# A change to a kernel

A Trainium2 kernel in Tile. Each change is traced through the code before it is run; then its result is given, and at the end why.

## The inputs

From the reference program:

~~~python
D_MODEL = 1024
BATCH = 1
SEQ = 1024
DEPTH = 1
DEC_BATCH = 1
DEC_SEQ = 256
PAST_LEN = 128
GRID_W = 64
GDN_HEADS = 4
GDN_DK = 128
GDN_DV = 128
CONV_K = 5
CHUNK = 64
ATT_HEADS = 4
ATT_KV_HEADS = 2
ATT_HD = 128
ATT_GROUP = ATT_HEADS // ATT_KV_HEADS
Q_BLOCK = 128
ROPE_THETA = 10000.0
D_FF = 4 * D_MODEL
EPS = 1e-6
GDN_QK = GDN_HEADS * GDN_DK
GDN_VW = GDN_HEADS * GDN_DV
GDN_CONV_W = 2 * GDN_QK + GDN_VW
ATT_Q = ATT_HEADS * ATT_HD
ATT_KV = ATT_KV_HEADS * ATT_HD
MIX_WIDTH = GDN_VW + ATT_Q
IN_SIZES = (GDN_CONV_W, GDN_VW, GDN_HEADS, GDN_HEADS, GDN_HEADS, GDN_HEADS, ATT_Q, ATT_KV, ATT_KV)
IN_WIDTH = sum(IN_SIZES)
kernel_name = "hybrid_bidir_gdn_axial_gqa_encoder"
_drawn_inputs = setup_inputs
def setup_inputs(seed: int = 0) -> dict:
    key = jax.random.key(seed)
    ks = jax.random.split(key, 20)
    f32 = jnp.float32
    def gain(k, shape):
        return 1.0 + 0.1 * jax.random.normal(k, shape, f32)
    dt = jnp.exp(jax.random.uniform(ks[6], (DEPTH, 2, GDN_HEADS), f32, math.log(0.001), math.log(0.1)))
    dt_bias = dt + jnp.log(-jnp.expm1(-dt))
    A_log = jnp.log(jax.random.uniform(ks[7], (DEPTH, 2, GDN_HEADS), f32, 1.0, 16.0))
    return {
        "x_prompt": jax.random.normal(ks[0], (BATCH, SEQ, D_MODEL), f32),
        "x_sample": jax.random.normal(ks[1], (DEC_BATCH, DEC_SEQ, D_MODEL), f32),
        "norm_mix_pre": gain(ks[2], (DEPTH, D_MODEL)),
        "w_in": jax.random.normal(ks[3], (DEPTH, D_MODEL, IN_WIDTH), f32) * D_MODEL ** -0.5,
        "conv_w": jax.random.normal(ks[4], (DEPTH, CONV_K, GDN_CONV_W), f32) * CONV_K ** -0.5,
        "A_log_f": A_log[:, 0],
        "A_log_b": A_log[:, 1],
        "dt_bias_f": dt_bias[:, 0],
        "dt_bias_b": dt_bias[:, 1],
        "gdn_norm_w": gain(ks[8], (DEPTH, GDN_DV)),
        "q_norm_w": gain(ks[9], (DEPTH, ATT_HD)),
        "k_norm_w": gain(ks[10], (DEPTH, ATT_HD)),
        "w_out": jax.random.normal(ks[11], (DEPTH, MIX_WIDTH, D_MODEL), f32) * MIX_WIDTH ** -0.5,
        "norm_mix_post": gain(ks[12], (DEPTH, D_MODEL)),
        "norm_mlp_pre": gain(ks[13], (DEPTH, D_MODEL)),
        "w_up": jax.random.normal(ks[14], (DEPTH, D_MODEL, D_FF), f32) * D_MODEL ** -0.5,
        "w_down": jax.random.normal(ks[15], (DEPTH, D_FF, D_MODEL), f32) * D_FF ** -0.5,
        "norm_mlp_post": gain(ks[16], (DEPTH, D_MODEL)),
    }
def setup_inputs(seed=0):
    import zlib
    import numpy as np
    out = dict(_drawn_inputs(seed))
    spreads = {}
    factors = {'q_norm_w': 3.855, 'k_norm_w': 3.766}
    for name, (base, spread) in spreads.items():
        noise = np.random.default_rng([zlib.crc32(name.encode()), seed]).standard_normal(out[name].shape)
        drawn = base * np.exp(spread * noise) if base else spread * noise
        out[name] = __import__('jax').numpy.asarray(drawn.astype(out[name].dtype))
    for name, factor in factors.items():
        out[name] = (out[name] * factor).astype(out[name].dtype)
    return out
~~~

## The kernel

This version passes the check below. Parts that the changes do not touch are left out, as marked.

~~~python
import math
from contextlib import ExitStack
import numpy as np
import concourse.bass as bass
import concourse.tile as tile
from concourse import mybir
F32 = mybir.dt.float32
F32R = mybir.dt.float32r
BF16 = mybir.dt.bfloat16
I32 = mybir.dt.int32
AF = mybir.ActivationFunctionType
ALU = mybir.AluOpType
AX = mybir.AxisListType
PSUM = bass.MemoryType.PSUM
DRAM = bass.MemoryType.DRAM
DM = 1024
NT = 10
TOK = 1280
NPR = 8
H = 4
KD = 8
FF = 4096
EPS = 1e-6
MAGIC = float(0x5F3759DF)
SEQS = ((0, 8), (8, 2))
Q = 2
LA = 15
VP = 2
NPB = 2
WI = 11
UT = 8
ORDER = (
    "K0 K0 K0 K0 E0 E0 E0 E0 K1 E0 K1 S0 K1 K1 L0 E1 E1 V0 V0 E1 E1 L0 E1 K2 K2 K2 K2 E2 E2 E2 V1 E2 E2 "
    "V1 S1 K3 S2 K3 K3 L1 L1 V2 K3 L2 V2 V3 V3 E3 L2 a0 a0 E3 E3 a4 E3 E3 a4 S3 L3 a5 L3 a5 a6 a6 a1 a1 "
    "a2 a2 a3 a3 a7 a7"
)
def consts():
    idx = np.arange(128)
    ident = np.eye(128, dtype=np.float32)
    lt = (idx[:, None] < idx[None, :]).astype(np.float32)
    le = (idx[:, None] <= idx[None, :]).astype(np.float32)
    cst = np.concatenate([ident, lt, lt.T, le, le.T], axis=1)
    t = np.arange(1024)
    inv = 10000.0 ** (-np.arange(32, dtype=np.float64) / 32)
    row = inv[:, None] * (t // 64)[None, :]
    col = inv[:, None] * (t % 64)[None, :]
    cos = np.concatenate([np.cos(row)] * 2 + [np.cos(col)] * 2)
    sin = np.concatenate([-np.sin(row), np.sin(row), -np.sin(col), np.sin(col)])
    rope = np.stack([cos, sin], axis=1).astype(np.float32)
    return np.ascontiguousarray(cst), np.ascontiguousarray(rope)
def build(ctx, tc, I, O):
    nc = tc.nc
    V, S, G, T, SP = nc.vector, nc.scalar, nc.gpsimd, nc.tensor, nc.sync
    def pool(name, bufs=1, side=None, space=None):
        kw = {}
        if side:
            kw["side"] = side
        if space is not None:
            kw["space"] = space
        return tc.tile_pool(name=name, bufs=bufs, **kw)
    def f32(ap):
        return ap.bitcast(F32)
    def split(hi, lo, src, heng=None, leng=None):
        (S.copy if heng is None else heng)(hi, src)
        (V if leng is None else leng).tensor_tensor(lo, src, f32(hi), ALU.subtract)
    def rsqrt(p, out, ss, n, inv_n, tag, x_out=None):
        x = x_out if x_out is not None else p.tile([128, n], F32, tag=f"{tag}x", name=f"{tag}x")
        xh = p.tile([128, n], F32, tag=f"{tag}h", name=f"{tag}h")
        y = p.tile([128, n], F32, tag=f"{tag}y", name=f"{tag}y")
        t = p.tile([128, n], F32, tag=f"{tag}t", name=f"{tag}t")
# ... lines 71 to 74 left out
        for i in range(3):
            if n == 1:
                V.scalar_tensor_tensor(t, y, xh, y, ALU.mult, ALU.mult)
            else:
                V.tensor_tensor(t, y, y, ALU.mult)
                V.tensor_tensor(t, t, xh, ALU.mult)
            V.scalar_tensor_tensor(out if i == 2 else y, t, 1.5, y, ALU.add, ALU.mult)
    const = ctx.enter_context(pool("const"))
    gcs = ExitStack()
    gc = gcs.enter_context(pool("gc", side="right"))
    ps = ctx.enter_context(pool("ps", space=PSUM))
    pst = ExitStack()
    ps2 = [pst.enter_context(pool("ps2", space=PSUM))]
    dr = ctx.enter_context(pool("dr", space=DRAM))
    eps = const.tile([128, 1], F32, name="eps")
    G.memset(eps, EPS)
    z_d = dr.tile([TOK, 512], F32, name="z_d")
    aqkv_d = [dr.tile([128, TOK], F32, name=f"aqkv{j}_d") for j in range(6)]
    arot_d = [dr.tile([128, TOK], F32, name=f"arot{j}_d") for j in range(8)]
    scale = 128.0 ** -0.5
    og_d = dr.tile([TOK, 512], F32, name="og_d")
    vis_d = [dr.tile([128, NT, 9, 128], F32, name=f"vis{h}_d") for h in range(H)]
    oT_d = dr.tile([128, NT, 4, 128], F32, name="oT_d")
    x1_d = dr.tile([TOK, DM], F32, name="x1_d")
    def mm_tile(name="mm"):
        return ps.tile([128, 512], F32, tag="mm", name=name, bufs=3)
    def b_tile(tag, bufs, own=None):
        def get(name=None):
            return (own or ps2[0]).tile([128, 512], F32, tag=tag, name=name or tag, bufs=bufs)
        return get
    tr_tile = b_tile("tr", 2, ps)
    tq_tile = b_tile("tq", 1)
    iv_tile = b_tile("iv", 1)
    at_tile = b_tile("at", 1)
    ch_tile = b_tile("ch", 2)
    po_tile = b_tile("po", 1)
    pd_tile = b_tile("pd", 3)
    def x_rows(t):
        return I["x_prompt"][t * 128:(t + 1) * 128] if t < NPR else I["x_sample"][(t - NPR) * 128:(t - NPR + 1) * 128]
    def y_rows(t):
        return O["y_prompt"][t * 128:(t + 1) * 128] if t < NPR else O["y_sample"][(t - NPR) * 128:(t - NPR + 1) * 128]
    tstack = ExitStack()
    tp_ = tstack.enter_context(pool("tp"))
    hstack = ExitStack()
    hp = hstack.enter_context(pool("hp"))
    h_hi = hp.tile([128, KD, TOK], F32R, name="h_hi")
    h_lo = hp.tile([128, KD, TOK], F32R, name="h_lo")
    gates = gc.tile([128, NT, 16], F32, name="gates")
# ... lines 123 to 126 left out
    def x_load(t):
        x = xs.tile([128, DM], F32, tag="x", name="x", bufs=3)
        SP.dma_start(out=x, in_=x_rows(t))
        return x
    x = x_load(0)
    ident = const.tile([128, 128], F32, name="ident")
    SP.dma_start(out=ident, in_=I["c_cst"][:, 0:128])
    wpre = xs.tile([128, DM], F32, name="wpre")
    SP.dma_start(out=wpre, in_=I["norm_mix_pre"].partition_broadcast(128))
    def to_T(p, xn, d_hi, d_lo, t):
        for g in range(2):
            tp = tr_tile("xt")
            for k in range(4):
                T.transpose(tp[:, k * 128:(k + 1) * 128], xn[:, (g * 4 + k) * 128:(g * 4 + k + 1) * 128], ident)
            src = tp.rearrange("p (k c) -> p k c", k=4)
            hi = d_hi[:, g * 4:g * 4 + 4, t * 128:(t + 1) * 128]
            lo = d_lo[:, g * 4:g * 4 + 4, t * 128:(t + 1) * 128]
            split(hi, lo, src)
    def x_proc(t, x):
        junk = xs.tile([128, DM], F32, tag="junk", name="junk", bufs=1)
        ss = xs.tile([128, 1], F32, tag="ss", name="ss", bufs=3)
        S.activation(junk, x, AF.Square, accum_out=ss)
        rs = xs.tile([128, 1], F32, tag="rs", name="rs", bufs=3)
        rsqrt(xs, rs, ss, 1, 1.0 / DM, "n0")
        xn = xs.tile([128, DM], F32, tag="xn", name="xn", bufs=2)
        V.scalar_tensor_tensor(xn, x, rs, wpre, ALU.mult, ALU.mult)
        to_T(xs, xn, h_hi, h_lo, t)
    w_in = I["w_in"]
    def load_block(segs):
        wts = []
        for k in range(KD):
            raw = xp.tile([128, 512], F32, tag="wraw", name="wraw", bufs=4)
# ... lines 159 to 162 left out
            whi = xp.tile([128, 512], F32R, tag="whi", name="whi", bufs=8)
            wlo = xp.tile([128, 512], F32R, tag="wlo", name="wlo", bufs=8)
# ... lines 165 to 167 left out
    def nat_mm(t, wts):
        tk = slice(t * 128, (t + 1) * 128)
        pm = mm_tile("pn")
        for k in range(KD):
            whi, wlo = wts[k]
            T.matmul(pm, lhsT=h_hi[:, k, tk], rhs=whi, start=(k == 0), stop=False)
            T.matmul(pm, lhsT=h_hi[:, k, tk], rhs=wlo, start=False, stop=False)
            T.matmul(pm, lhsT=h_lo[:, k, tk], rhs=whi, start=False, stop=(k == KD - 1))
        return pm
    def nat_z(t, wts):
        tk = slice(t * 128, (t + 1) * 128)
        pm = nat_mm(t, wts)
        th = xp.tile([128, 512], F32, tag="th", name="th", bufs=2)
        S.activation(th, pm, AF.Tanh, scale=0.5)
        zs = xp.tile([128, 4, 128], F32, tag="zs", name="zs", bufs=2)
        V.scalar_tensor_tensor(zs.rearrange("p a b -> p (a b)"), th, 1.0, pm, ALU.add, ALU.mult)
        G.tensor_tensor(zs, zs, gw[:, None, :].to_broadcast([128, 4, 128]), ALU.mult)
        SP.dma_start(out=z_d[tk], in_=zs.rearrange("p a b -> p (a b)"))
    x_proc(0, x)
    wz = load_block([(1536, 512)])
    gw = gc.tile([128, 128], F32, name="gw")
    SP.dma_start(out=gw, in_=I["gdn_norm_w"].partition_broadcast(128))
# ... lines 190 to 194 left out
    incl = gc.tile([128, 2, 128], F32, name="incl")
    SP.dma_start(out=incl, in_=I["c_cst"][:, 384:640].rearrange("p (a b) -> p a b", a=2))
    m_le, m_ge = incl[:, 0], incl[:, 1]
    strict = gc.tile([128, 2, 128], F32R, name="strict")
    G.dma_start(out=strict, in_=I["c_cst"][:, 128:384].rearrange("p (a b) -> p a b", a=2))
    r_lt, r_gt = strict[:, 0], strict[:, 1]
    m_lt, m_gt = f32(r_lt), f32(r_gt)
    identr = gc.tile([128, 128], F32R, name="identr")
    V.tensor_copy(identr, ident)
    nmask = gc.tile([128, 2, 128], F32R, name="nmask")
    V.tensor_scalar(nmask, f32(strict), -1e30, None, ALU.mult)
    ones1 = gc.tile([128, 1], F32, name="ones1")
    G.memset(ones1, 1.0)
    ssa = gc.tile([128, 6, NT], F32, name="ssa")
    rsa = const.tile([128, 6, NT], F32, name="rsa")
    nsa = const.tile([128, 4, NT], F32, name="nsa")
    nw = gc.tile([128, 2, 2], F32, name="nw")
    rows = xp.tile([60, 128], F32, name="rows")
    SP.dma_start(out=rows, in_=I["conv_w"].rearrange("k (c p) -> (k c) p", p=128))
    nrow = xp.tile([2, 2, 128], F32, name="nrow")
    for i, nm in enumerate(("q_norm_w", "k_norm_w")):
        SP.dma_start(out=nrow[i:i + 1, 0], in_=I[nm][None, :])
# ... lines 217 to 224 left out
    cw = gc.tile([128, 5, 12], F32, name="cw")
    V.tensor_scalar(cw.rearrange("p k c -> p (k c)"), pw[:, 0:60], 0.5, None, ALU.mult)
    gw_raw = xp.tile([128, KD, 16], F32, name="gw_raw")
    SP.dma_start(out=gw_raw, in_=w_in[:, 2048:2064].rearrange("(k p) c -> p k c", p=128))
    gw2 = xp.tile([128, KD, 32], F32R, name="gw2")
    split(gw2[:, :, 0:16], gw2[:, :, 16:32], gw_raw)
    for t0, n in ((0, 512), (512, 512), (1024, 256)):
# ... lines 232 to 236 left out
        gT = xp.tile([32, 512], F32, tag="gT", name="gT", bufs=2)
# ... lines 238 to 242 left out
        pv = pt[:, :m * 32].rearrange("p (j c) -> p j c", j=m)
        tmp = xp.tile([128, 4, 16], F32, tag="gtmp", name="gtmp", bufs=2)
# ... lines 245 to 251 left out
    ab = gt.tile([128, 2, 8], F32, name="ab")
    for i, nm in enumerate(("A_log_f", "A_log_b", "dt_bias_f", "dt_bias_b")):
        SP.dma_start(out=ab[:, i // 2, (i % 2) * 4:(i % 2) * 4 + 4], in_=I[nm].partition_broadcast(128))
    na = gt.tile([128, 8], F32, name="na")
    S.activation(na, ab[:, 0], AF.Exp)
    V.tensor_scalar(na, na, -1.0, None, ALU.mult)
    NG = NT * 8
    beta = gc.tile([128, NT, 8], F32, name="beta")
    gg = gt.tile([128, NT, 8], F32, name="gg")
    gtmp = gt.tile([128, 4, NT, 8], F32, name="gtmp2")
# ... lines 262 to 281 left out
    gr = gc.tile([128, 2, NT, 8], F32R, name="gr")
    split(gr[:, 0], gr[:, 1], gg)
    ones = gt.tile([128, 128], F32, name="ones")
    G.memset(ones, 1.0)
    cum = gc.tile([128, 3, NT, 8], F32, name="cum")
    pc = tr_tile("pc")[:, 0:240].rearrange("p (a t c) -> p a t c", a=3, t=NT)
    for d in range(2):
        gd = gg[:, :, 4 * d:4 * d + 4]
# ... lines 290 to 292 left out
    negc = gc.tile([128, NT, 8], F32, name="negc")
    V.tensor_scalar(negc, cum[:, 0], -1.0, None, ALU.mult)
    gts.close()
    gp = gst.enter_context(pool("gp", side="right"))
    rqa = gc.tile([128, H, NT], F32, name="rqa")
    sca = gc.tile([128, H, NT, 2], F32, name="sca")
    X64 = gp.tile([128, NT, 64], F32, name="X64")
    G.memset(X64, 0.0)
    def col(t):
        return slice(t * 128 + (2 if t >= NPR else 0), t * 128 + (2 if t >= NPR else 0) + 128)
    def proj_T(c, dst, segs):
        wts = []
        for g in range(2):
            raw = tp_.tile([128, 4, 128], F32, tag="wraw", name="wraw", bufs=2)
            SP.dma_start(out=raw, in_=w_in[g * 512:(g + 1) * 512, c:c + 128].rearrange("(k p) c -> p k c", p=128))
            whi = tp_.tile([128, 4, 128], F32R, tag="whi", name="whi", bufs=3)
            wlo = tp_.tile([128, 4, 128], F32R, tag="wlo", name="wlo", bufs=3)
            split(whi, wlo, raw)
            wts.append((whi, wlo))
        for t0, n, c0 in segs:
            pm = mm_tile("pt")
            for k in range(KD):
                whi, wlo = (w[:, k % 4] for w in wts[k // 4])
                T.matmul(pm[:, :n], lhsT=whi, rhs=h_hi[:, k, t0:t0 + n], start=(k == 0), stop=False)
                T.matmul(pm[:, :n], lhsT=whi, rhs=h_lo[:, k, t0:t0 + n], start=False, stop=False)
                T.matmul(pm[:, :n], lhsT=wlo, rhs=h_hi[:, k, t0:t0 + n], start=False, stop=(k == KD - 1))
            S.copy(dst[:, c0:c0 + n], pm[:, :n])
    def sum_sq(p, tp, n, ss):
        for j in range(n):
            junk = p.tile([128, 128], BF16, tag="gj", name="gj", bufs=1)
            S.activation(junk, tp[:, j * 128:(j + 1) * 128], AF.Square, accum_out=ss[:, j:j + 1])
    att = {}
    def att_proj(j):
        if not att:
            rope = gp.tile([128, 2, 1282], F32, tag="qk", name="rope", bufs=2)[:, :, 0:1024]
            SP.dma_start(out=rope, in_=I["c_rope"])
            att[0] = rope
        rope = att[0]
        c = (2064 + j * 128, 2576 + (j - 4) * 128, 2832 + (j - 6) * 128)[max(0, j - 2) // 2]
        raw = tp_.tile([128, TOK], F32, tag="cp", name="araw", bufs=2)
        proj_T(c, raw, ((0, 512, 0), (512, 512, 512), (1024, 256, 1024)))
        if j < 6:
            SP.dma_start(out=aqkv_d[j], in_=raw)
            xw = tp_.tile([128, TOK], F32, tag="cy", name="axw", bufs=1)
            for b in range(4):
                SP.dma_start(out=xw[b * 32:b * 32 + 32], in_=aqkv_d[j][(b ^ 1) * 32:(b ^ 1) * 32 + 32])
        yield
        for t0 in range(0, NT, 4):
            n = min(4, NT - t0)
            tp = at_tile("at")
            for i in range(n):
                T.transpose(tp[:, i * 128:(i + 1) * 128], raw[:, (t0 + i) * 128:(t0 + i + 1) * 128], ident)
            if j < 6:
                sum_sq(gp, tp, n, ssa[:, j, t0:t0 + n])
            else:
                cs = slice(t0 * 128, (t0 + n) * 128)
                vn = gp.tile([128, 512], F32, tag="kn", name="avn", bufs=3)[:, :n * 128]
                S.copy(vn, tp[:, :n * 128])
                SP.dma_start(out=arot_d[j][:, cs], in_=vn)
        if j >= 6:
            return
        rs = rsa[:, j]
        rsqrt(gp, rs, ssa[:, j], NT, 1.0 / 128, "na")
        w = nw[:, j // 4]
        for c0, n in ((0, 1024), (1024, 256)):
            cs = slice(c0, c0 + n)
            V.scalar_tensor_tensor(raw[:, cs], raw[:, cs], w[:, 0:1], rope[:, 0, :n], ALU.mult, ALU.mult)
            V.scalar_tensor_tensor(xw[:, cs], xw[:, cs], w[:, 1:2], rope[:, 1, :n], ALU.mult, ALU.mult)
        G.tensor_tensor(raw, raw, xw, ALU.add)
        if j >= 4:
            for t0 in range(0, NT, 4):
                n = min(4, NT - t0)
                pr = at_tile("prk")
                for i in range(n):
                    T.matmul(pr[:, i * 128:(i + 1) * 128], lhsT=rs[:, t0 + i:t0 + i + 1].to_broadcast([128, 128]), rhs=ident,
                             start=True, stop=True)
                cs = slice(t0 * 128, (t0 + n) * 128)
                V.tensor_tensor(raw[:, cs], raw[:, cs], pr[:, :n * 128], ALU.mult)
        else:
            V.tensor_scalar(rs, rs, scale, None, ALU.mult)
            V.tensor_scalar(nsa[:, j], rs, -1.0, None, ALU.mult)
        SP.dma_start(out=arot_d[j], in_=raw)
    def conv_proj(ct, dst):
        cp = tp_.tile([128, 1286], F32, tag="cp", name="cp", bufs=2)
        for c0 in (0, 1026, 1284):
            G.memset(cp[:, c0:c0 + 2], 0.0)
        proj_T(ct * 128, cp, ((0, 512, 2), (512, 512, 514), (1024, 256, 1028)))
        yield
        y = tp_.tile([128, 1282], F32, tag="cy", name="cy", bufs=1)
        S.activation(y, cp[:, 0:1282], AF.Copy, scale=cw[:, 0, ct:ct + 1])
        S.activation(dst, cp[:, 4:1286], AF.Copy, scale=cw[:, 4, ct:ct + 1])
        for i in range(1, 4):
            V.scalar_tensor_tensor(y, cp[:, i:i + 1282], cw[:, i, ct:ct + 1], y, ALU.mult, ALU.add)
        G.tensor_tensor(y, y, dst, ALU.add)
        S.activation(dst, y, AF.Tanh)
        V.scalar_tensor_tensor(dst, dst, 1.0, y, ALU.add, ALU.mult)
    qks, irks, Cs, Rms = {}, {}, {}, {}
    def gdn_qk(h):
        qk = gp.tile([128, 2, 1282], F32, tag="qk", name="qk", bufs=2)
        qks[h] = qk
        yield from conv_proj(4 + h, qk[:, 1])
        ssq = gp.tile([128, 2, NT], F32, tag="ssq", name="ssq", bufs=2)
        for t0 in range(0, NT, 4):
            n = min(4, NT - t0)
            tp = tq_tile("kt")
            for j in range(n):
                T.transpose(tp[:, j * 128:(j + 1) * 128], qk[:, 1, col(t0 + j)], ident)
            sum_sq(gp, tp, n, ssq[:, 1, t0:t0 + n])
            for d in range(2):
                kn = gp.tile([128, 4, 128], F32, tag="kn", name="kn", bufs=3)
                for j in range(n):
                    S.activation(kn[:, j], tp[:, j * 128:(j + 1) * 128], AF.Copy,
                                 scale=cum[:, 1, t0 + j, 4 * d + h:4 * d + h + 1])
                SP.dma_start(out=vis_d[h][:, t0:t0 + n, 6 - 4 * d], in_=kn[:, :n])
        yield
        yield from conv_proj(h, qk[:, 0])
        for t0 in range(0, NT, 4):
            n = min(4, NT - t0)
            tp = tq_tile("qt")
            for j in range(n):
                T.transpose(tp[:, j * 128:(j + 1) * 128], qk[:, 0, col(t0 + j)], ident)
            sum_sq(gp, tp, n, ssq[:, 0, t0:t0 + n])
        for a in range(2):
            SP.dma_start(out=vis_d[h][:, 0:NPR, 3 + a], in_=qk[:, a, 0:1024].rearrange("p (t c) -> p t c", c=128))
            SP.dma_start(out=vis_d[h][:, NPR:, 3 + a], in_=qk[:, a, 1026:1282].rearrange("p (t c) -> p t c", c=128))
        xq = gp.tile([128, 2, NT], F32, tag="xq", name="xq", bufs=2)
        rqk = gp.tile([128, 2, NT], F32, tag="rqk", name="rqk", bufs=2)
        fl = lambda a: a.rearrange("p c t -> p (c t)")
        rsqrt(gp, fl(rqk), fl(ssq), 2 * NT, 1.0, "ng", x_out=fl(xq))
        rq = rqa[:, h]
        V.tensor_scalar(rq, rqk[:, 0], 128.0 ** -0.5, None, ALU.mult)
        irk = gp.tile([128, NT], F32, tag="irk", name="irk", bufs=2)
        V.tensor_tensor(irk, xq[:, 1], rqk[:, 1], ALU.mult)
        rk2 = gp.tile([128, NT], F32, tag="rk2", name="rk2", bufs=2)
        V.tensor_tensor(rk2, rqk[:, 1], rqk[:, 1], ALU.mult)
        sc = sca[:, h]
        for d in range(2):
            V.tensor_tensor(sc[:, :, d], beta[:, :, 4 * d + h], rk2, ALU.mult)
        irks[h] = irk
    def gdn_v(h):
        vT = gp.tile([128, 1282], F32, tag="vT", name="vT", bufs=1)
        yield from conv_proj(8 + h, vT)
        irk = irks[h]
        for t0 in range(0, NT, 4):
            n = min(4, NT - t0)
            tp = tq_tile("vt")
            for j in range(n):
                T.transpose(tp[:, j * 128:(j + 1) * 128], vT[:, col(t0 + j)], ident)
            vn = gp.tile([128, 4, 128], F32, tag="kn", name="vn", bufs=3)
            for j in range(n):
                S.activation(vn[:, j], tp[:, j * 128:(j + 1) * 128], AF.Copy, scale=irk[:, t0 + j:t0 + j + 1])
            SP.dma_start(out=vis_d[h][:, t0:t0 + n, 5], in_=vn[:, :n])
    def gdn_e(h):
        qk, sc = qks[h], sca[:, h]
        C = gp.tile([128, NT, 2, 128], F32, tag="C", name="C", bufs=2)
        for t0, n in ((0, 2), (2, 2), (4, 2), (6, 2), (8, 2)):
            E = gp.tile([128, 2, 2, 128], F32, tag="E", name="E", bufs=2)
            pe = tr_tile("pe").rearrange("p (d j c) -> p d j c", d=2, j=2)
            for d in range(2):
                T.matmul(pe[:, d], lhsT=identr, rhs=nmask[:, 1 - d:2 - d].to_broadcast([128, 2, 128]), start=True, stop=False)
                R = gp.tile([128, 2, 2, 128], F32R, tag="ER", name="ER", bufs=1)
                (G if d == 0 else V).tensor_tensor(
                    R, incl[:, d][:, None, None, :].to_broadcast([128, 2, 2, 128]),
                    f32(gr[:, :, t0:t0 + 2, 4 * d + h])[:, :, :, None].to_broadcast([128, 2, 2, 128]), ALU.mult)
# ... lines 457 to 459 left out
            A = gp.tile([128, 2, 2, 128], F32, tag="A", name="A", bufs=1)
            for j in range(n):
                t = t0 + j
                pk = tr_tile("pk")
                T.matmul(pk[:, 0:256], lhsT=qk[:, 1, col(t)], rhs=qk[:, :, col(t)], start=True, stop=True)
                V.tensor_tensor(A[:, j], E[:, :, j], pk[:, None, 0:128].to_broadcast([128, 2, 128]), ALU.mult)
                for d in range(2):
                    V.scalar_tensor_tensor(C[:, t, d], pk[:, 128:256], sc[:, t, d:d + 1], E[:, d, j], ALU.mult, ALU.mult)
            SP.dma_start(out=vis_d[h][:, t0:t0 + n, 0], in_=A[:, :, 1])
            SP.dma_start(out=vis_d[h][:, t0:t0 + n, 7], in_=A[:, :, 0])
            if t0 < 8:
                yield
        Cs[h] = C
    def gdn_sub(h):
        C = Cs[h]
        Cc = gp.tile([128, 2, NT, 32], F32, tag="Cc", name="Cc", bufs=1)
        for b in range(4):
            bs = slice(32 * b, 32 * b + 32)
            S.mul(Cc[bs], C[bs, :, :, bs].rearrange("p t d c -> p d t c"), -1.0)
        Ct = gp.tile([128, NT, 32], F32, tag="Ct", name="Ct", bufs=1)
        V.transpose(Ct.rearrange("p t c -> p (t c)"), Cc[:, 0].rearrange("p t c -> p (t c)"))
        c_d = dr.tile([128, 2, NT, 32], F32, tag="c_d", name="c_d", bufs=2)
        SP.dma_start(out=c_d[:, 0], in_=Ct)
        SP.dma_start(out=c_d[:, 1], in_=Cc[:, 1])
        Rm = gp.tile([80, 32, 32], F32, tag="Rm", name="Rm", bufs=2)
        for b in range(4):
            SP.dma_start(out=Rm[20 * b:20 * b + 20], in_=c_d[32 * b:32 * b + 32].rearrange("j d t i -> (d t) j i"))
        G.memset(Rm.rearrange("p a b -> p (a b)")[:, 0:1024:33], 1.0)
        for p in range(31, 0, -1):
            n = 32 - p
            prod = gp.tile([80, 256], F32, tag="prod", name="prod", bufs=2)
            pv = prod[:, :p * n].rearrange("q (j c) -> q j c", j=p)
            V.tensor_tensor(pv, Rm[:, p, 0:p][:, :, None].to_broadcast([80, p, n]), Rm[:, p:p + 1, p:].to_broadcast([80, p, n]), ALU.mult)
            V.tensor_tensor(Rm[:, 0:p, p:], Rm[:, 0:p, p:], pv, ALU.add)
            G.memset(Rm[:, p, 0:p], 0.0)
        Rms[h] = Rm
        yield
    def gdn_lev(h):
        C, Rm = Cs[h], Rms[h]
        r_d = dr.tile([80, 32, 32], F32, tag="r_d", name="r_d", bufs=2)
        SP.dma_start(out=r_d, in_=Rm)
        Rc = gp.tile([128, 2, NT, 32], F32, tag="Rc", name="Rc", bufs=1)
        for b in range(4):
            bs = slice(32 * b, 32 * b + 32)
            SP.dma_start(out=Rc[bs].rearrange("j d t i -> j (d t) i"), in_=r_d[20 * b:20 * b + 20].rearrange("n j i -> j n i"))
        Rt = gp.tile([128, 2, NT, 32], F32, tag="Rt", name="Rt", bufs=1)
        fl4 = lambda a: a.rearrange("p d t c -> p (d t c)")
# ... lines 507 to 509 left out
        def blk(b, n=32):
            return slice(n * b, n * b + n)
        SD = (((0, 1), (2, 3)), ((1, 0), (3, 2)))
        ph = iv_tile("ph")[:, 0:320].rearrange("p (t c) -> p t c", t=NT)
        for t in range(NT):
            for d in range(2):
                for s, e in SD[d]:
                    T.matmul(ph[blk(e), t], lhsT=C[blk(s), t, d, blk(e)], rhs=Xc[d][blk(s), t], start=True, stop=True)
        Hs = gp.tile([128, NT, 32], F32, tag="Hs", name="Hs", bufs=1)
        S.copy(Hs, ph)
        py = iv_tile("py")[:, 0:320].rearrange("p (t c) -> p t c", t=NT)
        for t in range(NT):
            for d in range(2):
                for s, e in SD[d]:
                    T.matmul(py[blk(s), t], lhsT=Hs[blk(e), t], rhs=Yc[d][blk(e), t], start=True, stop=True)
        px = iv_tile("px")[:, 0:320].rearrange("p (t c) -> p t c", t=NT)
        for t in range(NT):
            for d in range(2):
# ... lines 528 to 539 left out
        H2 = gp.tile([128, NT, 64], F32, tag="H2", name="H2", bufs=1)
        for t0 in (0, 5):
# ... lines 542 to 547 left out
        for t0 in (0, 5):
# ... lines 549 to 555 left out
        SP.dma_start(out=vis_d[h][:, :, 1], in_=C[:, :, 1])
        SP.dma_start(out=vis_d[h][:, :, 8], in_=C[:, :, 0])
    FN = dict(K=gdn_qk, V=gdn_v, E=gdn_e, S=gdn_sub, L=gdn_lev, a=att_proj)
# ... lines 559 to 567 left out
    gp = gst.enter_context(pool("gs", side="right"))
    def vis_load(h, i, ts):
        both = []
        for d in range(2):
            vis = gp.tile([128, 6, 128], F32, tag="vis", name="vis", bufs=10)
            src = vis_d[h][:, ts[d], 3 - 3 * d:9 - 3 * d]
            for a, b in ((0, 6),) if i else ((2, 6),) if d == 0 else ((0, 3), (5, 6)):
                SP.dma_start(out=vis[:, a:b], in_=src[:, a:b])
            both.append(vis)
        return both
# ... lines 578 to 580 left out
    def load_rot(j, c0, n, hi, lo, leng):
        x = ap.tile([128, 512], F32, tag="ax", name="ax", bufs=3)[:, :n]
        SP.dma_start(out=x, in_=arot_d[j][:, c0:c0 + n])
        split(hi, lo, x, leng=leng)
    def load_k(kv):
        hi = ap.tile([128, TOK], F32R, tag="k_hi", name="k_hi", bufs=2)
        lo = ap.tile([128, TOK], F32R, tag="k_lo", name="k_lo", bufs=2)
        for c0, n in ((0, 512), (512, 512), (1024, 256)):
            load_rot(4 + kv, c0, n, hi[:, c0:c0 + n], lo[:, c0:c0 + n], V)
        return hi, lo
    def load_v(kv):
        hi = ap.tile([128, NT, 128], F32R, tag="v_hi", name="v_hi", bufs=2)
        lo = ap.tile([128, NT, 128], F32R, tag="v_lo", name="v_lo", bufs=2)
        fl = lambda a: a.rearrange("p t c -> p (t c)")
        for c0, n in ((0, 512), (512, 512), (1024, 256)):
            load_rot(6 + kv, c0, n, fl(hi)[:, c0:c0 + n], fl(lo)[:, c0:c0 + n], V)
        return hi, lo
    def s_tile():
        return ps.tile([128, 512], F32, tag="mm", name="ps_s", bufs=3)
    def p_slots():
        while True:
            for tag, n in (("wraw", 2), ("whi", 3), ("wlo", 3)):
                for _ in range(n):
                    yield tp_.tile([128, 512], F32, tag=tag, name="P", bufs=n)
            for _ in range(NPB):
                yield ap.tile([128, 512], F32, tag="P", name="P", bufs=NPB)
            for tag, n in (("cp", 2), ("cy", 1)):
                for _ in range(n):
                    x = tp_.tile([128, 2, 512], F32, tag=tag, name="P", bufs=n)
                    yield x[:, 0]
                    yield x[:, 1]
    P_slots = p_slots()
    def att_S(k, qc, j, t0, n, q0, q):
# ... lines 614 to 618 left out
        mx = ap.tile([128, 2], F32, tag="mx", name="mx", bufs=4)
        sm = ap.tile([128, 2], F32, tag="sm", name="sm", bufs=4)
# ... lines 621 to 641 left out
    def att_PV(v, t0, n, c, Ps, po):
        v_hi, v_lo = v
        w = len(Ps) * 128
        tp = tr_tile("ptr")
        for i, Pt in enumerate(Ps):
            T.transpose(tp[:, i * 128:(i + 1) * 128], Pt[c // 4][:, c % 4 * 128:c % 4 * 128 + 128], ident)
        p_hi = ap.tile([128, 512], F32R, tag="p_hi", name="p_hi", bufs=3)
        p_lo = ap.tile([128, 512], F32R, tag="p_lo", name="p_lo", bufs=3)
        split(p_hi[:, :w], p_lo[:, :w], tp[:, :w])
        T.matmul(po[:, :w], lhsT=v_hi[:, t0 + c], rhs=p_hi[:, :w], start=(c == 0), stop=False)
        T.matmul(po[:, :w], lhsT=v_hi[:, t0 + c], rhs=p_lo[:, :w], start=False, stop=False)
        T.matmul(po[:, :w], lhsT=v_lo[:, t0 + c], rhs=p_hi[:, :w], start=False, stop=(c == n - 1))
    groups = [(kv, g, t0, n, q0) for kv in range(2) for g in range(2) for t0, n in SEQS for q0 in range(t0, t0 + n, 4)]
    NGR = len(groups)
    ks, vs_, qcs, pend = {}, {}, {}, {}
    def load_q(i):
        kv, g, t0, n, q0 = groups[i]
        w = min(4, n) * 128
        hi = ap.tile([128, 512], F32R, tag="q_hi", name="q_hi", bufs=3)
        lo = ap.tile([128, 512], F32R, tag="q_lo", name="q_lo", bufs=3)
        load_rot(2 * kv + g, q0 * 128, w, hi[:, :w], lo[:, :w], G)
        qcs[i] = (hi, lo)
    def all_S():
        for i, (kv, g, t0, n, q0) in enumerate(groups):
            pend[i] = []
            for q in range(q0, q0 + min(4, n)):
                pend[i].append(att_S(ks[kv], qcs[i], 2 * kv + g, t0, n, q0, q))
                yield
    stream = all_S()
    def open_S(i):
        return sum(len(x) for j, p in pend.items() if j >= i for x in p)
    def need_S(i):
        while i < NGR and len(pend.get(i, ())) < min(4, groups[i][3]):
            next(stream)
# ... lines 676 to 682 left out
    oa = gp.tile([128, NT, H, 128], F32, name="oa")
    seen = {}
    state = {}
    def step(h, q, i, ts, n):
# ... lines 687 to 695 left out
        if i:
# ... lines 697 to 701 left out
            o1 = gp.tile([128, 2, 128], F32, tag="o1", name="o1", bufs=3)
            for d in range(2):
                hd = 4 * d + h
                r = gp.tile([128, 128], F32, tag="r", name="r", bufs=4)
# ... lines 706 to 711 left out
        vt = gp.tile([128, 2, 128], F32, tag="vt", name="vt", bufs=3)
# ... lines 713 to 715 left out
        if not last:
            for d in range(2):
                T.matmul(p3[:, d], lhsT=vs[d][2], rhs=vt[:, d], start=True, stop=True)
            Sn = gp.tile([128, 2, 128], F32, tag="St", name="St", bufs=10)
# ... lines 720 to 741 left out
    def finish(ts):
        zt = gp.tile([128, 2, H, 128], F32, tag="zt", name="zt", bufs=2)
        so = gp.tile([128, 2, H], F32, tag="so", name="so", bufs=2)
        for i, t in enumerate(ts):
            SP.dma_start(out=zt[:, i], in_=z_d[t * 128:(t + 1) * 128].rearrange("p (h c) -> p h c", h=H))
            for h in range(H):
                junk = gp.tile([128, 128], BF16, tag="gj", name="gj", bufs=1)
                S.activation(junk, oa[:, t, h], AF.Square, scale=rqa[:, h, t:t + 1], accum_out=so[:, i, h:h + 1])
        ro = gp.tile([128, 2, H], F32, tag="ro", name="ro", bufs=2)
# ... lines 751 to 758 left out
        for q, (t0, n) in enumerate(SEQS):
# ... lines 760 to 770 left out
    wraw = [wo.tile([128, DM], F32, tag="wo_lo", name=f"wo_raw{k}", bufs=KD + 1) for k in range(KD)]
    for k in range(KD):
        SP.dma_start(out=wraw[k], in_=I["w_out"][k * 128:(k + 1) * 128])
    def convert_w():
        for k in range(KD):
            whi = wo.tile([128, DM], F32R, name=f"wo_hi{k}")
            wlo = wo.tile([128, DM], F32R, tag="wo_lo", name=f"wo_lo{k}", bufs=KD + 1)
            split(whi, wlo, wraw[k])
            wts.append((whi, wlo))
            yield
    wcv = convert_w()
    def out_prep(t):
        tk = slice(t * 128, (t + 1) * 128)
        o_hi = wo.tile([128, 8, 128], F32R, tag="o_hi", name="o_hi", bufs=2)
        o_lo = wo.tile([128, 8, 128], F32R, tag="o_lo", name="o_lo", bufs=2)
        og = wo.tile([128, 512], F32, tag="og", name="og", bufs=1)
        SP.dma_start(out=og, in_=og_d[tk])
        tp = ch_tile("otr")
# ... lines 789 to 791 left out
        oa_t = wo.tile([128, 4, 128], F32, tag="oat", name="oa_t", bufs=1)
        SP.dma_start(out=oa_t, in_=oT_d[:, t])
        split(o_hi[:, 4:8], o_lo[:, 4:8], oa_t)
        return o_hi, o_lo
    wpo = wo.tile([128, DM], F32, name="wpo")
    SP.dma_start(out=wpo, in_=I["norm_mix_post"].partition_broadcast(128))
    def out_mm(t, o_hi, o_lo, p):
        ss = p.tile([128, 3], F32, tag="ss", name="ss", bufs=2)
        mix = p.tile([128, DM], F32, tag="mix", name="mix", bufs=1 if p is wo else 2)
# ... lines 801 to 812 left out
    for i, (kv, g, t0, n, q0) in enumerate(groups):
# ... lines 814 to 831 left out
        ot = ap.tile([128, 512], F32, tag="ot", name="ot", bufs=2)
        S.copy(ot[:, :w], po[:, :w])
        SP.dma_start(out=oT_d[:, q0:q0 + nq, kv * 2 + g], in_=ot[:, :w].rearrange("p (t c) -> p t c", t=nq))
# ... lines 835 to 839 left out
    HT = NT // 2
    HW = HT * 128
    SW = HW // 2
    NP = FF // 256
    ma = ctx.enter_context(pool("ma"))
    u0 = ctx.enter_context(pool("u0"))
    def place(p, i):
        return p, f"p{i}"
    def p_tile5(slot, shape=(4, SW), name="m", dt=F32):
        return slot[0].tile([128, *shape], dt, tag=slot[1], name=name, bufs=1)
    UP = ((0, 0), (1, 1), (4, 5), (5, 6), (3, 4), (6, 2), (2, 3))
# ... lines 851 to 857 left out
    wpm = pp.tile([128, DM], F32, name="wpm")
    SP.dma_start(out=wpm, in_=I["norm_mlp_pre"].partition_broadcast(128))
    def rsqrt_dm(p, ss):
        r = p.tile([128, 4], F32, tag="rsq", name="rsq", bufs=2)
        S.activation(r[:, 0:1], ss, AF.Sqrt, scale=1.0 / DM, bias=eps)
        V.tensor_scalar(r[:, 1:2], ss, -0.5 / DM, -0.5 * EPS, ALU.mult, ALU.add)
        yield
        V.reciprocal(r[:, 0:1], r[:, 0:1])
        V.scalar_tensor_tensor(r[:, 2:3], r[:, 0:1], r[:, 1:2], r[:, 0:1], ALU.mult, ALU.mult)
        V.scalar_tensor_tensor(r[:, 3:4], r[:, 2:3], 1.5, r[:, 0:1], ALU.add, ALU.mult)
        return r[:, 3:4]
    def run(g):
        try:
            while True:
                next(g)
        except StopIteration as e:
            return e.value
    def x_tile(t):
        x = pp.tile([128, DM], F32, tag="x", name="x", bufs=1)
        SP.dma_start(out=x, in_=x_rows(t))
        return x
    def out_norm(t, x, ss, mix):
        tk = slice(t * 128, (t + 1) * 128)
        V.tensor_tensor(ss[:, 0:1], ss[:, 0:1], ss[:, 1:2], ALU.add)
        rs = yield from rsqrt_dm(pp, ss[:, 0:1])
        V.scalar_tensor_tensor(x, mix, rs, x, ALU.mult, ALU.add)
        SP.dma_start(out=x1_d[tk], in_=x)
        S.activation(mix, x, AF.Square, accum_out=ss[:, 2:3])
        yield
        rs = yield from rsqrt_dm(pp, ss[:, 2:3])
        V.scalar_tensor_tensor(mix, x, rs, wpm, ALU.mult, ALU.mult)
    def halves(t):
        c0 = t % HT * 128
        for i in range(2):
            lo, n = max(c0, i * SW), min(c0 + 128, i * SW + SW) - max(c0, i * SW)
            if n > 0:
                yield i, slice(lo - i * SW, lo - i * SW + n), slice(lo - c0, lo - c0 + n)
# ... lines 895 to 914 left out
    def prep_m(j, i, leng=None):
        mh[j, i] = p_tile5(h_slot[j, i], name="mh", dt=F32R)
        ml[j, i] = p_tile5(mspare[0], name="ml", dt=F32R)
        split(mh[j, i], ml[j, i], mc[j, i], leng=leng)
        mtag[j, i], mspare[0] = mspare[0], m_slot[j, i]
    NF = 6
    PASSES = [*((p, (0,)) for p in range(NF)), *((p, (0, 1)) for p in range(NF, NP)), *((p, (1,)) for p in range(NF))]
    raws = {}
    def up_raw(n):
        p = PASSES[n][0]
        raws[n] = (u1 if n % 2 else u0).tile([128, KD, 256], F32, tag="uraw", name="uraw", bufs=1)
        SP.dma_start(out=raws[n], in_=I["w_up"][:, p * 256:(p + 1) * 256].rearrange("(k p) c -> p k c", p=128))
    NM = 6
# ... lines 928 to 969 left out
    def p_tile():
        nprod[0] += 1
        return (pd_tile, pd_tile, pd_tile, mm_tile, mm_tile, mm_tile, tr_tile, tr_tile)[(nprod[0] - 1) % 8]("pd")
    r_d = [dr.tile([128, NP, HW], F32, name=f"r{j}_d") for j in range(7)]
    a21_d = dr.tile([128, Q, HW], F32, name="a21_d")
    seq = [(n, i) for n in range(len(PASSES)) for i in range(7)]
    ua = {}
    def up_sums(n):
        a11, a12, a21, a22 = (raws[n][:, k:k + 4, f:f + 128] for f in (0, 128) for k in (0, 4))
        s = [uw.tile([128, 4, 128], F32, tag=f"us{x}", name="us", bufs=1) for x in range(4)]
        ua[n] = [a11, a12, a22, *s]
        eng = V if PASSES[n][1] != (0, 1) else G
        eng.tensor_tensor(s[0], a21, a22, ALU.add)
        eng.tensor_tensor(s[1], s[0], a11, ALU.subtract)
        eng.tensor_tensor(s[2], a11, a21, ALU.subtract)
        eng.tensor_tensor(s[3], a12, s[1], ALU.subtract)
    def up_w(n, i):
        if n not in ua:
            up_sums(n)
        hi = uw.tile([128, 4, 128], F32R, tag="uhi", name="uhi", bufs=3)
        lo = uw.tile([128, 4, 128], F32R, tag="ulo", name="ulo", bufs=3)
        split(hi, lo, ua[n][UP[i][0]])
        return hi, lo
    def up_mm(w, b, i):
        pm = p_tile()[:, :SW]
        for k in range(4):
            T.matmul(pm, lhsT=w[0][:, k], rhs=mh[b, i][:, k], start=(k == 0), stop=False)
            T.matmul(pm, lhsT=w[1][:, k], rhs=mh[b, i][:, k], start=False, stop=False)
            T.matmul(pm, lhsT=w[0][:, k], rhs=ml[b, i][:, k], start=False, stop=(k == 3))
        return pm
    def u_tile(tag):
        return ur.tile([128, SW], F32, tag=tag, name=tag, bufs=2)
    def relu2(x):
        S.activation(x, x, AF.Relu)
        S.activation(x, x, AF.Square)
# ... lines 1005 to 1007 left out
        def out(j, x):
            SP.dma_start(out=r_d[j][:, p, h * SW:h * SW + SW], in_=x)
# ... lines 1010 to 1048 left out
    DN = ((0, "b11", ((1, 1), (0, 0))), (1, "b21", ((0, 0),)), (5, "t3", ((1, 1), (0, 1))), (6, "b22", ((0, 1),)),
          (3, "t1", ((1, 1), (1, 0))), (2, "t4", ((1, 0),)), (4, "t2", ((1, 1),)))
    NC = NP // Q
    PART = [NP - Q - Q * n for n in range(NC)]
    NS = 7 * (NC - 1)
    slots = {}
    def ring(name, n, shape, dt=F32):
        return p_tile5(slots[name][n % len(slots[name])], shape, name, dt)
# ... lines 1057 to 1078 left out
    def r_src(n, s):
        return r_d[DN[s % 7][0]][:, PART[n]:PART[n] + Q]
    def down_r(s):
        fr[s] = ring("fr", s, (Q, HW))
        SP.dma_start(out=fr[s], in_=r_src(s // 7, s))
    def w_split(n, name, hi):
        raw, slot = db[n].pop(name)
        lo = p_tile5(db[n]["spare"], (Q, 512), "dl", F32R)
        split(hi, lo, raw, leng=G)
        db[n]["spare"] = slot
        return hi, lo
    def down_prep(s):
        n, i = divmod(s, 7)
        fo[s] = hi, lo = ring("fhi", s, (Q, HW), F32R), ring("flo", s, (Q, HW), F32R)
        S.copy(hi, fr[s])
        if i % 2:
            G.tensor_tensor(lo, fr[s], f32(hi), ALU.subtract)
        dw[s] = w_split(n, DN[i][1], ring("dhi", s, (Q, 512), F32R))
        yield
        if i % 2 == 0:
            V.tensor_tensor(lo, fr[s], f32(hi), ALU.subtract)
        del fr[s]
    def half(t, d):
        return acc[t][:, d * 512:(d + 1) * 512]
    seen_acc = set()
    def prod(r, w, c, targets):
        pm = p_tile()
        tk = slice(c * 128, c * 128 + 128)
# ... lines 1107 to 1163 left out
    acc = [ac.tile([128, DM], F32, name=f"acc{t}") for t in range(NT)]
    lrow, lwt, lraw = {}, {}, {}
    lslots = []
    def last_row(x):
        src = a21_d if x == (1, 0) else r_d[{(0, 0): 0, (0, 1): 1, (1, 1): 2}[x]][:, :Q]
        raw = (u0, u1)[len(lrow) % 2].tile([128, Q, HW], F32, tag="uraw", name="lr", bufs=1)
        SP.dma_start(out=raw, in_=src)
        lrow[x] = hi, lo = [p_tile5(lslots.pop(0), (Q, HW), "lrow", F32R) for _ in range(2)]
        split(hi, lo, raw)
    def last_w(x):
        raw, slot = lraw[x]
        lwt[x] = hi, lo = [p_tile5(lslots.pop(0), (Q, 512), "lwt", F32R) for _ in range(2)]
        split(hi, lo, raw, leng=G)
        lslots.append(slot)
# ... lines 1178 to 1207 left out
    SP.dma_start(out=wpf, in_=I["norm_mlp_post"].partition_broadcast(128))
    def rows_of(c, h):
        for g in range(2):
            lo, hi = max(c * 128, g * SW), min(c * 128 + 128, g * SW + SW)
            if hi > lo:
                t0 = g * HW + h * SW + lo - g * SW
                yield slice(lo - c * 128, hi - c * 128), t0, t0 + hi - lo
    def y_out(t0, t1, cs):
        return O["y_prompt"][t0:t1, cs] if t1 <= NPR * 128 else O["y_sample"][t0 - NPR * 128:t1 - NPR * 128, cs]
    def x1_tiles(c):
        x = (u1, u0)[c % 2].tile([128, 2, DM], F32, tag="uraw", name="x1", bufs=1)
        for h in range(2):
            for rs, t0, t1 in rows_of(c, h):
                SP.dma_start(out=x[rs, h], in_=x1_d[t0:t1])
        return x
    def fix(c):
        G.tensor_tensor(half(c, 1), half(c + HT, 1), half(c, 1), ALU.subtract)
        G.tensor_tensor(half(c + HT, 0), half(c + HT, 1), half(c + HT, 0), ALU.subtract)
    def rest(c, h, ss):
        t = c + h * HT
        last = (c, h) == (HT - 1, 1)
        r = ac.tile([128, 4], F32, tag="rsq", name="rsq", bufs=3)
# ... lines 1230 to 1250 left out
    for c in range(HT):
        tk = slice(c * 128, c * 128 + 128)
        for h in range(2):
            ss = ac.tile([128, 2], F32, tag="ss", name="ss", bufs=3)
# ... lines 1255 to 1273 left out
_INS = [
# ... lines 1275 to 1277 left out
_OUTS = {"y_prompt": (1024, DM), "y_sample": (256, DM)}
def kernel(**inputs):
# ... lines 1280 to 1282 left out
    arrays, I, O = {}, {}, {}
    cst, rope = consts()
    host = {k: np.ascontiguousarray(inputs[k][0]) for k in _INS}
    host["c_cst"], host["c_rope"] = cst, rope
    for name, a in host.items():
        arrays[f"in_{name}"] = a
        I[name] = nc.dram_tensor(f"in_{name}", a.shape, F32, kind="ExternalInput").ap()
    for name, shape in _OUTS.items():
        O[name] = nc.dram_tensor(f"out_{name}", shape, F32, kind="ExternalOutput").ap()
# ... lines 1292 to 1297 left out
~~~

## The check

Each version is built for the chip and then run in the instruction-level simulator with its race detector on. The run must end, and the outputs must be finite and agree with the reference within bounds. A version can fail by a data race, a semaphore race, a deadlock, NaN or inf, wrong values, a read of memory that it has not written, or a refusal by the build. The simulator fills memory that was never written with NaN and refuses most reads of bytes that still belong to an earlier tile. Tile gives a tile its slot at its first write; tiles of one tag take their slots in the order in which the code first writes them, while other ready work may be reordered; a deadlock over slots is found when the kernel is built.

## Change 1, to the kernel above

~~~diff
--- before.py
+++ after.py
@@ -30,9 +30,9 @@
 WI = 11
 UT = 8
 ORDER = (
-    "K0 K0 K0 K0 E0 E0 E0 E0 K1 E0 K1 S0 K1 K1 L0 E1 E1 V0 V0 E1 E1 L0 E1 K2 K2 K2 K2 E2 E2 E2 V1 E2 E2 "
-    "V1 S1 K3 S2 K3 K3 L1 L1 V2 K3 L2 V2 V3 V3 E3 L2 a0 a0 E3 E3 a4 E3 E3 a4 S3 L3 a5 L3 a5 a6 a6 a1 a1 "
-    "a2 a2 a3 a3 a7 a7"
+    "K0 K0 K0 V0 K0 K0 V0 E0 K1 E0 V0 E0 E0 K1 E0 K1 a6 K1 K1 a6 E1 a7 E1 E1 a7 E1 E1 V1 S0 K2 S0 V1 S0 K2 S0 V1 S0 K2 "
+    "S0 K2 S0 K2 S0 K3 L0 L1 V2 L0 L1 E2 K3 E2 V2 E2 K3 E2 V2 E2 K3 K3 V3 E3 a4 E3 V3 E3 a4 E3 V3 E3 S1 a5 S1 a5 S1 a0 "
+    "S1 S1 a0 S1 a1 S1 S1 a1 L2 L3 a2 L2 L3 a2 a3 a3"
 )
 def consts():
     idx = np.arange(128)
@@ -103,9 +103,7 @@
             return (own or ps2[0]).tile([128, 512], F32, tag=tag, name=name or tag, bufs=bufs)
         return get
     tr_tile = b_tile("tr", 2, ps)
-    tq_tile = b_tile("tq", 1)
-    iv_tile = b_tile("iv", 1)
-    at_tile = b_tile("at", 1)
+    tq_tile = iv_tile = at_tile = b_tile("fx", 3)
     ch_tile = b_tile("ch", 2)
     po_tile = b_tile("po", 1)
     pd_tile = b_tile("pd", 3)
@@ -390,7 +388,12 @@
     def gdn_qk(h):
         qk = gp.tile([128, 2, 1282], F32, tag="qk", name="qk", bufs=2)
         qks[h] = qk
-        yield from conv_proj(4 + h, qk[:, 1])
+        pk_, pq_ = conv_proj(4 + h, qk[:, 1]), conv_proj(h, qk[:, 0])
+        next(pk_)
+        yield
+        next(pq_)
+        next(pk_, None)
+        yield
         ssq = gp.tile([128, 2, NT], F32, tag="ssq", name="ssq", bufs=2)
         for t0 in range(0, NT, 4):
             n = min(4, NT - t0)
@@ -405,7 +408,8 @@
                                  scale=cum[:, 1, t0 + j, 4 * d + h:4 * d + h + 1])
                 SP.dma_start(out=vis_d[h][:, t0:t0 + n, 6 - 4 * d], in_=kn[:, :n])
         yield
-        yield from conv_proj(h, qk[:, 0])
+        next(pq_, None)
+        yield
         for t0 in range(0, NT, 4):
             n = min(4, NT - t0)
             tp = tq_tile("qt")
@@ -432,6 +436,7 @@
     def gdn_v(h):
         vT = gp.tile([128, 1282], F32, tag="vT", name="vT", bufs=1)
         yield from conv_proj(8 + h, vT)
+        yield
         irk = irks[h]
         for t0 in range(0, NT, 4):
             n = min(4, NT - t0)
@@ -450,17 +455,22 @@
             pe = tr_tile("pe").rearrange("p (d j c) -> p d j c", d=2, j=2)
             for d in range(2):
                 T.matmul(pe[:, d], lhsT=identr, rhs=nmask[:, 1 - d:2 - d].to_broadcast([128, 2, 128]), start=True, stop=False)
-                R = gp.tile([128, 2, 2, 128], F32R, tag="ER", name="ER", bufs=1)
-                (G if d == 0 else V).tensor_tensor(
-                    R, incl[:, d][:, None, None, :].to_broadcast([128, 2, 2, 128]),
-                    f32(gr[:, :, t0:t0 + 2, 4 * d + h])[:, :, :, None].to_broadcast([128, 2, 2, 128]), ALU.mult)
+                R = gp.tile([128, 2, 2, 128], F32R, tag="ER", name="ER", bufs=2)
+                gd = f32(gr[:, :, t0:t0 + 2, 4 * d + h])
+                if d == 0:
+                    for i in range(2):
+                        for j in range(2):
+                            S.activation(R[:, i, j], incl[:, d], AF.Copy, scale=gd[:, i, j:j + 1])
+                else:
+                    V.tensor_tensor(R, incl[:, d][:, None, None, :].to_broadcast([128, 2, 2, 128]),
+                                    gd[:, :, :, None].to_broadcast([128, 2, 2, 128]), ALU.mult)
                 for i in range(2):
                     T.matmul(pe[:, d], lhsT=(r_gt, r_lt)[d], rhs=R[:, i], start=False, stop=(i == 1))
             S.activation(E, pe, AF.Exp)
             A = gp.tile([128, 2, 2, 128], F32, tag="A", name="A", bufs=1)
             for j in range(n):
                 t = t0 + j
-                pk = tr_tile("pk")
+                pk = tq_tile("pk")
                 T.matmul(pk[:, 0:256], lhsT=qk[:, 1, col(t)], rhs=qk[:, :, col(t)], start=True, stop=True)
                 V.tensor_tensor(A[:, j], E[:, :, j], pk[:, None, 0:128].to_broadcast([128, 2, 128]), ALU.mult)
                 for d in range(2):
@@ -470,30 +480,35 @@
             if t0 < 8:
                 yield
         Cs[h] = C
-    def gdn_sub(h):
-        C = Cs[h]
-        Cc = gp.tile([128, 2, NT, 32], F32, tag="Cc", name="Cc", bufs=1)
-        for b in range(4):
-            bs = slice(32 * b, 32 * b + 32)
-            S.mul(Cc[bs], C[bs, :, :, bs].rearrange("p t d c -> p d t c"), -1.0)
-        Ct = gp.tile([128, NT, 32], F32, tag="Ct", name="Ct", bufs=1)
-        V.transpose(Ct.rearrange("p t c -> p (t c)"), Cc[:, 0].rearrange("p t c -> p (t c)"))
-        c_d = dr.tile([128, 2, NT, 32], F32, tag="c_d", name="c_d", bufs=2)
-        SP.dma_start(out=c_d[:, 0], in_=Ct)
-        SP.dma_start(out=c_d[:, 1], in_=Cc[:, 1])
-        Rm = gp.tile([80, 32, 32], F32, tag="Rm", name="Rm", bufs=2)
-        for b in range(4):
-            SP.dma_start(out=Rm[20 * b:20 * b + 20], in_=c_d[32 * b:32 * b + 32].rearrange("j d t i -> (d t) j i"))
-        G.memset(Rm.rearrange("p a b -> p (a b)")[:, 0:1024:33], 1.0)
+    def gdn_sub(pair):
+        Rm = gp.tile([80, 2, 32, 32], F32, tag="Rm", name="Rm", bufs=1)
+        for i in range(2):
+            h = 2 * pair + i
+            C = Cs[h]
+            Cc = gp.tile([128, 2, NT, 32], F32, tag="Cc", name="Cc", bufs=1)
+            for b in range(4):
+                bs = slice(32 * b, 32 * b + 32)
+                S.mul(Cc[bs], C[bs, :, :, bs].rearrange("p t d c -> p d t c"), -1.0)
+            Ct = gp.tile([128, NT, 32], F32, tag="Ct", name="Ct", bufs=1)
+            V.transpose(Ct.rearrange("p t c -> p (t c)"), Cc[:, 0].rearrange("p t c -> p (t c)"))
+            c_d = dr.tile([128, 2, NT, 32], F32, tag="c_d", name="c_d", bufs=2)
+            SP.dma_start(out=c_d[:, 0], in_=Ct)
+            SP.dma_start(out=c_d[:, 1], in_=Cc[:, 1])
+            for b in range(4):
+                SP.dma_start(out=Rm[20 * b:20 * b + 20, i], in_=c_d[32 * b:32 * b + 32].rearrange("j d t i -> (d t) j i"))
+            Rms[h] = Rm[:, i]
+        G.memset(Rm.rearrange("p h a b -> p h (a b)")[:, :, 0:1024:33], 1.0)
+        yield
         for p in range(31, 0, -1):
             n = 32 - p
-            prod = gp.tile([80, 256], F32, tag="prod", name="prod", bufs=2)
-            pv = prod[:, :p * n].rearrange("q (j c) -> q j c", j=p)
-            V.tensor_tensor(pv, Rm[:, p, 0:p][:, :, None].to_broadcast([80, p, n]), Rm[:, p:p + 1, p:].to_broadcast([80, p, n]), ALU.mult)
-            V.tensor_tensor(Rm[:, 0:p, p:], Rm[:, 0:p, p:], pv, ALU.add)
-            G.memset(Rm[:, p, 0:p], 0.0)
-        Rms[h] = Rm
-        yield
+            prod = gp.tile([80, 2, 256], F32, tag="prod", name="prod", bufs=1)
+            pv = prod[:, :, :p * n].rearrange("q h (j c) -> q h j c", j=p)
+            V.tensor_tensor(pv, Rm[:, :, p, 0:p][:, :, :, None].to_broadcast([80, 2, p, n]),
+                            Rm[:, :, p:p + 1, p:].to_broadcast([80, 2, p, n]), ALU.mult)
+            V.tensor_tensor(Rm[:, :, 0:p, p:], Rm[:, :, 0:p, p:], pv, ALU.add)
+            G.memset(Rm[:, :, p, 0:p], 0.0)
+            if p % 5 == 0:
+                yield
     def gdn_lev(h):
         C, Rm = Cs[h], Rms[h]
         r_d = dr.tile([80, 32, 32], F32, tag="r_d", name="r_d", bufs=2)
~~~

### Trace

1. Hunks in order.
 - `ORDER`: new interleaving; K takes five tokens, V three, S0/S1 eight each; the first attention token becomes `a6`, ahead of K2 and K3.
 - PSUM: `tq_tile`, `iv_tile`, `at_tile` share one tag `fx`, bufs 3.
 - `gdn_qk`: q projection starts early; yields change; touches tags `cp`, `cy`, `qk`.
 - `gdn_v`: one extra yield.
 - `gdn_e`: `ER` bufs 2, d=0 product moves from G to S; `pk` moves from `tr` to `fx`.
 - `gdn_sub`: takes a pair; `Rm` [80,2,32,32] bufs 1; `prod` [80,2,256] bufs 1; seven yields.

2. Token counts against steps. `gdn_qk` has four yields, so five steps; K0 appears 3+2 = 5 times, and K1, K2, K3 five times each. `gdn_v` has three steps; V0 to V3 appear three times each. `gdn_e` yields for t0 = 0, 2, 4, 6, so five steps; E0 to E3 appear five times each. `gdn_sub` yields once after the memset, then at p = 30, 25, 20, 15, 10, 5: eight steps, matching eight S0 and eight S1. The runner (559-567) is left out; the counts agree with the generators.

3. PSUM banks. `ps` holds mm 3 + tr 2 = 5. `ps2` held 1+1+1 for these tags and now holds 3, so eight banks either way. In space this closes.

4. `gdn_e` operands. `S.activation(R[:, i, j], incl[:, d], AF.Copy, scale=gd[:, i, j:j + 1])` reads SBUF [128,128] with a [128,1] scale and writes an F32R tile; the d=1 branch is the old V form. `for j` in the inner loop is shadowed later by `for j in range(n)`, and `i` by `for i in range(2)`; neither is carried over. ER grows by 2 KiB per partition; the pool total cannot be formed. `pk[:, 0:256]` fits a bank.

5. `gdn_sub`. p=31: n=1, pv is 31 wide; p=16: 16·16 = 256, exactly the width; p=1: n=31, pv 31 wide. Each reads row p of `Rm` and updates rows 0..p-1 in columns p onward, per head. The diagonal is set by `G.memset(... 0:1024:33, 1.0)` after both heads' DMAs in program order on the same tile, which Tile orders. `Rms[h] = Rm[:, i]` is read by `gdn_lev` at L0, L1, after the eighth S0. S1's Rm waits for L0 and L1, which are emitted earlier. Bytes: Rm 8 KiB ×1 replaces 4 KiB ×2; prod 2 KiB ×1 replaces 1 KiB ×2. This closes.

6. C, bufs 2. S0 reads C0 and C1 after the fifth E0 and E1. E2's C takes C0's slot after the second L0; the tokens run `L0 L1 V2 L0 L1 E2`, so that release is emitted first. E3's C follows L1. No trouble.

7. Tag `qk`, bufs 2. Which tiles use it, and in what order are they first written? qk0, at the second K0. qk1, at the second K1. Then `a6`: att_proj begins with `if not att:` and makes `rope = gp.tile([128, 2, 1282], F32, tag="qk", name="rope", bufs=2)` and `SP.dma_start(out=rope, ...)`. j=6 itself never uses rope, but the load happens there because a6 is the first attention token. Previously the first was a0, emitted after all K tokens and after E2 had ended. So rope is now third: it takes qk0's slot after the fifth E0, which precedes a6. Rope's last readers are `rope[:, 0, :n]` and `rope[:, 1, :n]` in the second a3, the last token. It holds its slot until the end of ORDER.

8. So qk2 and qk3 must share the one other slot. qk2 is first written at the second K2, after the fifth E1 and the last reading of qk1 by K1; fine. qk3 then needs qk2 released. qk2's last readers are the fifth E2's `T.matmul(pk[:, 0:256], lhsT=qk[:, 1, col(t)], rhs=qk[:, :, col(t)], ...)`.

9. Where does K3 stand against E2? Tokens: `K3 L0 L1 V2 L0 L1 E2 K3 E2 V2 E2 K3 E2 V2 E2 K3 K3`. The second K3 runs `next(pk_, None)`, whose `S.activation(dst, cp[:, 4:1286], ...)` is qk3's first write. At that point only E2's first step (t0=0) is emitted. That write must wait for the second to fifth E2. Is that alone a cycle? Not necessarily: other ready work may be reordered past it, so the question becomes whether E2's remaining steps need anything behind K3.

10. Follow `fx`. The second E2 (t0=2) and third E2 (t0=4) take pk tiles before the third K3. The third K3 then takes `tp = tq_tile("kt")` three times (t0 = 0, 4, 8), each first written by `T.transpose(tp[...], qk[:, 1, col(t0 + j)], ident)` with qk = qk3. After that the fourth E2 (t0=6) takes two pk and the fifth E2 (t0=8) two more, from the same tag `fx`. Tiles of one tag are first written in code order, so the fourth E2's pk cannot be written before K3's kt.

11. Closing the loop: kt transpose needs qk3[:,1]; qk3's first write needs a `qk` slot; rope keeps one until a3 and qk2 keeps the other until the fifth E2; the fifth E2's pk comes after kt in `fx`. Could rope free its slot first? The a0 to a5 tokens need rope itself, and their at tiles (`at_tile("at")`, also `fx`) stand later still in the order. No way out. In the old code pk lay in `tr` and E2 ended before K3's dst was written, so neither half of the cycle existed.

12. Secondary check on `cp`, bufs 2, at the same place: first K3 takes one, first V2 the other, and the second K3's q projection needs a third tile. It waits for K3's k tile or V2's. K3's k convolution is stuck on qk3, and V2's convolution needs `cy` (bufs 1), whose earlier user in code order is K3's y. These are victims of the same stall, and also wait for E2.

13. Remaining place: the first phases of K0 and K1. qk0 and qk1 have two slots with rope not yet made; K1's kt tiles stand between E0's, but qk1 has its own free slot, so nothing waits on E0. This part flows, as does V0 after K0's fifth step, which sets `irks[0]`.

14. Weighing: numerics, banks and shapes look sound where printed. The cycle qk3 → qk2's release → E2's pk → K3's kt → qk3 follows from ORDER and the two tags on every schedule that keeps tag order. The forecast is a deadlock over slots, found when the kernel is built. Remaining doubt is an SBUF refusal from the larger `ER`, or a freedom in the order of `fx` that the printed rule does not allow.

Verdict before the run: it deadlocks (chance of passing: 5 in 100).

### Result

The version deadlocked.

~~~text
DeadlockException: Deadlock detected!
Tile cp_3554 (needed by I-3555, InstMemset from kernel.py::376) is waiting for a slot of tag 'cp' (without tag= or offset=, a tile's tag is its name) of pool 'tp' (bufs=2); all of that tag's slots are held by cp_2965, cp_3324.
Tile qk_2964 (needed by I-3650, InstActivation from kernel.py::381) is waiting for a slot of tag 'qk' (without tag= or offset=, a tile's tag is its name) of pool 'gp' (bufs=2); all of that tag's slots are held by qk_2467, rope_1897.
Tile cy_3686 (needed by I-3687, InstActivation from kernel.py::380) is waiting for a slot of tag 'cy' (without tag= or offset=, a tile's tag is its name) of pool 'tp' (bufs=1); all of that tag's slots are held by cy_3648.
Tile pt_3965 (needed by I-3966, InstMatmult from kernel.py::314) is waiting for a slot of tag 'mm' of pool 'ps' (bufs=3); all of that tag's slots are held by pt_3570, pt_3596, pt_3622.
Tile wraw_4433 (needed by I-4434, InstDMACopy from kernel.py::305) is waiting for a slot of tag 'wraw' (without tag= or offset=, a tile's tag is its name) of pool 'tp' (bufs=2); all of that tag's slots are held by wraw_4080, wraw_4427.
Tile whi_4082 (needed by I-4084, InstTensorCopy from kernel.py::64) is waiting for a slot of tag 'whi' (without tag= or offset=, a tile's tag is its name) of pool 'tp' (bufs=3); all of that tag's slots are held by whi_3955, whi_3961, whi_4076.
Tile E_4044 (needed by I-4059, InstActivation from kernel.py::469) is waiting for a slot of tag 'E' (without tag= or offset=, a tile's tag is its name) of pool 'gp' (bufs=2); all of that tag's slots are held by E_3790, E_3848.
Tile pe_4209 (needed by I-4210, InstMatmult from kernel.py::457) is waiting for a slot of tag 'tr' of pool 'ps' (bufs=2); all of that tag's slots are held by pe_4045, pe_4171.
[cut]
~~~

## Trying a fix

Steps 7 to 11 found this: qk_2964 is K3's `qk`, held off by K2's qk_2467 and rope_1897, which `a6` creates. The repair must delay the rope until a token with j < 6 reads it, keeping the new ORDER and both buffers.

~~~diff
--- before.py
+++ after.py
@@ -322,9 +322,9 @@
     att = {}
     def att_proj(j):
-        if not att:
+        if j < 6 and not att:
             rope = gp.tile([128, 2, 1282], F32, tag="qk", name="rope", bufs=2)[:, :, 0:1024]
             SP.dma_start(out=rope, in_=I["c_rope"])
             att[0] = rope
-        rope = att[0]
+        rope = att.get(0)
         c = (2064 + j * 128, 2576 + (j - 4) * 128, 2832 + (j - 6) * 128)[max(0, j - 2) // 2]
         raw = tp_.tile([128, TOK], F32, tag="cp", name="araw", bufs=2)
~~~

K3's `qk` now takes K1's slot, and the rope is first written at a4, into K2's slot, after the fifth E2. No bytes are added. V3's second token waits for `cy` until a4's second, which should be able to pass it. The hidden risk is the interleaving L0 L1 L0 L1: `X64` is one tile for all heads, and if it carries data over the left-out yield of `gdn_lev`, values come out wrong. That weighs noticeably. Chance of passing: 68 in 100.

The patched version passed the check.

The run confirms that the build orders the program and the outputs agree within the check's bounds; the patched version was not run on a chip. The patch removes the cycle and adds no wait by hand; the rope now waits for the last use of K2's `qk` instead of K0's. It gives up only the early rope load; `ORDER`, `fx` and the buffer counts stay. Returning `pk` to `tr` might also serve, untested. The forecast's worry over `X64` was a guess at left-out lines of `gdn_lev`; the outputs stayed within the check's bounds.

## Why change 1 failed

The deciding rule, that tiles of one tag are first written in code order, comes from the stated check: an `E2` product cannot take an `fx` slot ahead of K3's `kt`, even when the last of these products alone would free the `qk` slot that K3 waits for, the other slot being held by the rope.

Before the change `pk` lay in `tr`, the first attention token stood after all K tokens, and `E2` had ended before K3 began.

On a chip. The build stops while the instructions are being ordered, so no program exists and nothing reaches a chip.

The trace in hindsight. The forecast of a deadlock was right, and steps 7 to 11 decided it. The message also bears out step 9's waiting `dst` activation and step 12's stalled `cp` and `cy` tiles. Its printed part names no `fx` tile, so that half of the cycle rests on the code and the stated rule.

Step 13 is false where it says "K1's kt tiles stand between E0's". `kt` is taken in the third K1, which follows the fifth E0 in `E0 E0 K1 E0 K1 a6`.

Step 6 rested partly on left-out lines of `gdn_lev`, and the trace did not examine the tiles of bufs 1 under interleaved L0 and L1 tokens. Step 2 rested on an unseen runner. The patched version keeps `ORDER` and the larger `ER` and passes, so neither these nor the SBUF doubt hid a fault that the check finds.

To carry over. When an emission order is rearranged, check what each generator allocates on its first call (here a long-lived table in a shared tag) and count that tag's slots left for the rest. Then follow merged tags in code order for a tile that waits on a later one.
